# Reordered vector and scalar work in the stick-breaking heads and the memory key/value units that run between them

A Trainium2 kernel in Tile, reviewed for correctness before it was run.

## The reference

~~~python
import math
import jax, jax.numpy as jnp
from jax import lax
import numpy as np
D_MODEL = 1024
BATCH = 1
SEQ = 512
DEPTH = 1
BLOCK = 128
EPS = 1e-6
HEAD_DIM = 64
SWA_Q_HEADS = 8
SWA_KV_HEADS = 2
SWA_WINDOW = 128
N_BUCKETS = 32
MAX_DISTANCE = 128
SB_HEADS = 8
MEM_LEN = 256
MEM_HEADS = 4
MEM_HEAD_DIM = 128
SWA_Q_W = SWA_Q_HEADS * HEAD_DIM
SWA_KV_W = SWA_KV_HEADS * HEAD_DIM
SB_W = SB_HEADS * HEAD_DIM
MEM_W = MEM_HEADS * MEM_HEAD_DIM
N_BRANCH = 3
IN_SPLITS = (SWA_Q_W, SWA_KV_W, SWA_KV_W, SB_W, SB_W, SB_W, MEM_W, N_BRANCH * D_MODEL)
IN_W = sum(IN_SPLITS)
D_FF = -(-8 * D_MODEL // (3 * 256)) * 256
kernel_name = "hybrid_gated_swa_stickbreak_memxattn_swiglu"
def rms_norm(x, g):
    xf = x.astype(jnp.float32)
    y = xf * lax.rsqrt(jnp.mean(xf * xf, axis=-1, keepdims=True) + EPS)
    return (y * g.astype(jnp.float32)).astype(x.dtype)
def t5_bucket(dist):
    max_exact = N_BUCKETS // 2
    d = jnp.maximum(dist, 0)
    df = jnp.maximum(d, 1).astype(jnp.float32)
    large = max_exact + (jnp.log(df / max_exact) / math.log(MAX_DISTANCE / max_exact)
                         * (N_BUCKETS - max_exact)).astype(jnp.int32)
    large = jnp.minimum(large, N_BUCKETS - 1)
    return jnp.where(d < max_exact, d, large)
def swa_sink_attention(q, k, v, sinks, rel_bias):
    B, S, Hq, d = q.shape
    Hkv = k.shape[2]
    G = Hq // Hkv
    nb = S // BLOCK
    qb = q.reshape(B, nb, BLOCK, Hkv, G, d)
    kb = k.reshape(B, nb, BLOCK, Hkv, d)
    vb = v.reshape(B, nb, BLOCK, Hkv, d)
    kband = jnp.concatenate([jnp.concatenate([jnp.zeros_like(kb[:, :1]), kb[:, :-1]], axis=1), kb], axis=2)
    vband = jnp.concatenate([jnp.concatenate([jnp.zeros_like(vb[:, :1]), vb[:, :-1]], axis=1), vb], axis=2)
    scores = jnp.einsum('bnqhgd,bnkhd->bnhgqk', qb, kband).astype(jnp.float32) * (d ** -0.5)
    dist = (jnp.arange(BLOCK)[:, None] + BLOCK) - jnp.arange(2 * BLOCK)[None, :]
    in_win = (dist >= 0) & (dist < SWA_WINDOW)
    bias = rel_bias.astype(jnp.float32)[t5_bucket(dist)]
    bias = bias.transpose(2, 0, 1).reshape(Hkv, G, BLOCK, 2 * BLOCK)
    k_abs = (jnp.arange(nb)[:, None] - 1) * BLOCK + jnp.arange(2 * BLOCK)[None, :]
    mask = in_win[None] & (k_abs >= 0)[:, None, :]
    scores = jnp.where(mask[None, :, None, None], scores + bias[None, None], -jnp.inf)
    sink = sinks.astype(jnp.float32).reshape(Hkv, G)[:, :, None, None]
    m = jnp.maximum(jnp.max(scores, axis=-1, keepdims=True), sink)
    p = jnp.exp(scores - m)
    w = p / (jnp.sum(p, axis=-1, keepdims=True) + jnp.exp(sink - m))
    out = jnp.einsum('bnhgqk,bnkhd->bnqhgd', w.astype(v.dtype), vband)
    return out.reshape(B, S, Hq * d)
def stick_breaking_attention(q, k, v):
    B, S, H, d = q.shape
    nb = S // BLOCK
    outs = []
    for i in range(nb):
        L = (i + 1) * BLOCK
        z = jnp.einsum('bqhd,bkhd->bhqk', q[:, i * BLOCK:L], k[:, :L]).astype(jnp.float32) * (d ** -0.5)
        t = i * BLOCK + jnp.arange(BLOCK)[:, None]
        causal = jnp.arange(L)[None, :] < t
        log_1m = jnp.where(causal, jax.nn.log_sigmoid(-z), 0.0)
        between = lax.cumsum(log_1m, axis=3, reverse=True) - log_1m
        a = jnp.where(causal, jnp.exp(jax.nn.log_sigmoid(z) + between), 0.0)
        outs.append(jnp.einsum('bhqk,bkhd->bqhd', a.astype(v.dtype), v[:, :L]))
    return jnp.concatenate(outs, axis=1).reshape(B, S, H * d)
def memory_cross_attention(q, mk, mv):
    B, S, H, d = q.shape
    z = jnp.einsum('bshd,bmhd->bhsm', q, mk).astype(jnp.float32) * (d ** -0.5)
    w = jax.nn.softmax(z, axis=-1)
    return jnp.einsum('bhsm,bmhd->bshd', w.astype(mv.dtype), mv).reshape(B, S, H * d)
def setup_inputs(seed: int = 0) -> dict:
    key = jax.random.key(seed)
    ks = jax.random.split(key, 20)
    f = jnp.float32
    def w(k, shape, fan_in):
        return jax.random.normal(k, shape, f) * fan_in ** -0.5
    def gain(k, n):
        return 1.0 + 0.01 * jax.random.normal(k, (DEPTH, n), f)
    return {
        "x": jax.random.normal(ks[0], (BATCH, SEQ, D_MODEL), f),
        "mem": jax.random.normal(ks[1], (BATCH, MEM_LEN, D_MODEL), f),
        "ln_mix_pre": gain(ks[2], D_MODEL),
        "ln_mix_post": gain(ks[3], D_MODEL),
        "w_in": w(ks[4], (DEPTH, D_MODEL, IN_W), D_MODEL),
        "swa_sinks": 0.5 * jax.random.normal(ks[5], (DEPTH, SWA_Q_HEADS), f),
        "rel_bias": 0.5 * jax.random.normal(ks[6], (N_BUCKETS, SWA_Q_HEADS), f),
        "ln_mem": gain(ks[7], D_MODEL),
        "w_mem_kv": w(ks[8], (DEPTH, D_MODEL, 2 * MEM_W), D_MODEL),
        "w_branch_swa": w(ks[9], (DEPTH, SWA_Q_W, D_MODEL), SWA_Q_W),
        "w_branch_sb": w(ks[10], (DEPTH, SB_W, D_MODEL), SB_W),
        "w_branch_mem": w(ks[11], (DEPTH, MEM_W, D_MODEL), MEM_W),
        "w_out": w(ks[12], (DEPTH, D_MODEL, D_MODEL), D_MODEL),
        "ln_ffn_pre": gain(ks[13], D_MODEL),
        "ln_ffn_post": gain(ks[14], D_MODEL),
        "w_gate": w(ks[15], (DEPTH, D_MODEL, D_FF), D_MODEL),
        "w_up": w(ks[16], (DEPTH, D_MODEL, D_FF), D_MODEL),
        "w_down": w(ks[17], (DEPTH, D_FF, D_MODEL), D_FF),
    }
def reference(x, mem, ln_mix_pre, ln_mix_post, w_in, swa_sinks, rel_bias, ln_mem, w_mem_kv,
              w_branch_swa, w_branch_sb, w_branch_mem, w_out, ln_ffn_pre, ln_ffn_post,
              w_gate, w_up, w_down):
    B, S, D = x.shape
    M = mem.shape[1]
    split_idx = list(np.cumsum(IN_SPLITS)[:-1])
    h = x
    for l in range(DEPTH):
        u = rms_norm(h, ln_mix_pre[l])
        proj = jnp.einsum('bsd,de->bse', u, w_in[l])
        qa, ka, va, qb, kb, vb, qm, gl = jnp.split(proj, split_idx, axis=-1)
        y_swa = swa_sink_attention(qa.reshape(B, S, SWA_Q_HEADS, HEAD_DIM),
                                   ka.reshape(B, S, SWA_KV_HEADS, HEAD_DIM),
                                   va.reshape(B, S, SWA_KV_HEADS, HEAD_DIM),
                                   swa_sinks[l], rel_bias)
        y_sb = stick_breaking_attention(qb.reshape(B, S, SB_HEADS, HEAD_DIM),
                                        kb.reshape(B, S, SB_HEADS, HEAD_DIM),
                                        vb.reshape(B, S, SB_HEADS, HEAD_DIM))
        mkv = jnp.einsum('bmd,de->bme', rms_norm(mem, ln_mem[l]), w_mem_kv[l])
        mk, mv = jnp.split(mkv, 2, axis=-1)
        y_mem = memory_cross_attention(qm.reshape(B, S, MEM_HEADS, MEM_HEAD_DIM),
                                       mk.reshape(B, M, MEM_HEADS, MEM_HEAD_DIM),
                                       mv.reshape(B, M, MEM_HEADS, MEM_HEAD_DIM))
        g = jax.nn.sigmoid(gl.reshape(B, S, N_BRANCH, D))
        merged = (g[:, :, 0] * jnp.einsum('bse,ed->bsd', y_swa, w_branch_swa[l])
                  + g[:, :, 1] * jnp.einsum('bse,ed->bsd', y_sb, w_branch_sb[l])
                  + g[:, :, 2] * jnp.einsum('bse,ed->bsd', y_mem, w_branch_mem[l]))
        mix = jnp.einsum('bsd,de->bse', merged, w_out[l])
        h = h + rms_norm(mix, ln_mix_post[l])
        u = rms_norm(h, ln_ffn_pre[l])
        a = jax.nn.silu(jnp.einsum('bsd,df->bsf', u, w_gate[l])) * jnp.einsum('bsd,df->bsf', u, w_up[l])
        ffn = jnp.einsum('bsf,fd->bsd', a, w_down[l])
        h = h + rms_norm(ffn, ln_ffn_post[l])
    return h
_drawn_inputs = setup_inputs
def setup_inputs(seed=0):
    import zlib
    import numpy as np
    out = dict(_drawn_inputs(seed))
    spreads = {}
    factors = {'ln_mix_pre': 5.191,
     'ln_mix_post': 35.479,
     'swa_sinks': 37.978,
     'ln_mem': 8.0,
     'ln_ffn_pre': 34.856,
     'ln_ffn_post': 62.54}
    for name, (base, spread) in spreads.items():
        noise = np.random.default_rng([zlib.crc32(name.encode()), seed]).standard_normal(out[name].shape)
        drawn = base * np.exp(spread * noise) if base else spread * noise
        out[name] = __import__('jax').numpy.asarray(drawn.astype(out[name].dtype))
    for name, factor in factors.items():
        out[name] = (out[name] * factor).astype(out[name].dtype)
    return out
~~~

## The kernel before

This version passed the check below.

Parts that the change does not touch are left out, as marked.

~~~python
import math
from contextlib import ExitStack
import numpy as np
import concourse.bass as bass
import concourse.tile as tile
from concourse import mybir
from concourse._compat import with_exitstack
F32 = mybir.dt.float32
F32R = mybir.dt.float32r
BF16 = mybir.dt.bfloat16
AF = mybir.ActivationFunctionType
ALU = mybir.AluOpType
AX = mybir.AxisListType
P = 128
D = 1024
S = 512
M = 256
KC = D // P
NT = S // P
NFF = 22
EPS = 1e-6
NEG = -3.0e38
SWA, SB, MEM = 0, 1, 2
LOAD_AHEAD = 4
SPLIT_AHEAD = 3
WARM = 11
# ... lines 27 to 82 left out
def tile_kernel(ctx, tc, a):
    nc = tc.nc
    base = ctx.enter_context(tc.tile_pool(name="base", bufs=1))
    ckp = ctx.enter_context(tc.tile_pool(name="ckp", bufs=68))
    sm = ctx.enter_context(tc.tile_pool(name="sm", bufs=16))
    psd = ctx.enter_context(tc.tile_pool(name="psd", bufs=2, space=bass.MemoryType.PSUM))
    psa = ctx.enter_context(tc.tile_pool(name="psa", bufs=6, space=bass.MemoryType.PSUM))
    drm = ctx.enter_context(tc.tile_pool(name="drm", bufs=1, space=bass.MemoryType.DRAM))
    first = ExitStack()
    wp = first.enter_context(tc.tile_pool(name="wp", bufs=3))
    cst = first.enter_context(tc.tile_pool(name="cst", bufs=1))
    def ck(name, dt=F32):
        return ckp.tile([P, 512], dt, tag="ck", name=name)
    def small(name, n=4):
        return sm.tile([P, 8], F32, tag="s", name=name)[:, :n]
    def dps(name):
        return psd.tile([P, 512], F32, tag="d", name=name)
    def aps(name):
        return psa.tile([P, 512], F32, tag="a", name=name)
    st = {}
    def split(raw, hi, lo, sign=1.0):
# ... lines 104 to 109 left out
        if "behind" in st:
            after(ins, st["behind"][0])
            after(lows, st["behind"][1])
        return ins
    uid = [0]
    def w_load(src, n):
        uid[0] += 1
        raw = wp.tile([P, 1024], F32, tag="raw", name=f"raw{uid[0]}", bufs=5)
        nc.sync.dma_start(raw[:, :n], src)
        return raw
    def w_split(raw, n):
        uid[0] += 1
        hi = wp.tile([P, 1024], F32R, tag="hi", name=f"hi{uid[0]}", bufs=4)
        lo = wp.tile([P, 1024], F32R, tag="lo", name=f"lo{uid[0]}", bufs=4)
# ... lines 124 to 127 left out
        if "chain" in st:
            after(ins, st["chain"])
        return hi, lo
    dn = Stream(w_load, w_split)
# ... lines 132 to 143 left out
    def after(ins, first):
        dep = mybir.DependencyInfo(mybir.DependencyClass.NoSync, mybir.DependencyReason.DATA)
        tc.add_manual_dep(ins.ins, first.ins.name, dep, reason="order")
    def fn(*args, **kw):
        ins = nc.scalar.activation(*args, **kw)
        for p in pin:
            after(ins, p)
        since.append(ins)
        return ins
    def table(name):
        ins = nc.scalar.preload_act_table_set(name)
        for x in since:
            after(ins, x)
        since.clear()
        pin[:] = [ins]
    def const(name, shape, pool=cst, eng=nc.sync):
        t = pool.tile(shape, F32, name=f"c_{name}")
        eng.dma_start(t[:, :], a[name])
        return t
    eps_t = base.tile([P, 16], F32, name="eps_t")[:, :1]
    nc.vector.memset(eps_t, EPS)
    ones = cst.tile([P, P], F32, name="ones")
# ... lines 166 to 173 left out
    def rstd_of(name, acc, n, bank):
# ... lines 175 to 178 left out
        rb = cst.tile([P, n], F32, name=f"rb_{name}")
# ... lines 180 to 182 left out
    def per_token(name, rb, n, bank):
# ... lines 184 to 186 left out
        rs = cst.tile([P, n // P], F32, name=f"rs_{name}")
# ... lines 188 to 277 left out
    TILE = dict(p1="x", p6="x", p7="x", p4="x", p5="y", p3="y", p2="w")
    SEVEN = ("p1", "p2", "p5", "p6", "p3", "p7", "p4")
# ... lines 280 to 285 left out
        return cols(right[p][k // 2], (k % 2) * 256, 256)
    def q_src(b, n, f, j):
        c = 17 + 8 * b + 4 * f + 2 * n
        return a["w_p"][:, c : c + 2, 4 * j : 4 * j + 4].rearrange("p g k n -> p g (k n)")
    def q_raw(b, n, key, f, j):
        uid[0] += 1
        raw = wp.tile([P, 1024], F32, tag="raw", name=f"qw{uid[0]}", bufs=5)
        nc.sync.dma_start(raw[:, :].rearrange("p (g m) -> p g m", g=2), q_src(b, n, f, j))
        qw[(b, n, key)] = raw
    def q_plus(b, n, key, f, j):
        raw = qw[(b, n, key)]
        nc.gpsimd.dma_start(raw[:, :].rearrange("p (g m) -> p g m", g=2), q_src(b, n, f, j), accum_op=ALU.add)
    def q_got(b, n, p):
        key = {"p5": "s", "p6": "s", "p3": "s", "p7": "t"}.get(p, p)
        def got():
            if (b, n, key) not in qw:
                q_raw(b, n, key, *{"p1": (0, 0), "p2": (0, 1), "p4": (1, 1)}[p])
            raw = qw[(b, n, key)]
            return (raw, -1.0) if p == "p3" else raw
        return got
    def q_sum(b, n, key):
        def add():
            x, y = qw[(b, n, "s")], qw[(b, n, key)]
            nc.vector.tensor_tensor(x[:, :], x[:, :], y[:, :], op=ALU.add)
        return add
    def q_end(b, n, p, ps):
        def done(i, f, src, sign=1.0):
            if b in st.get("sigmoid", ()):
                gate_out(b, n, i, f, src, sign)
                return
            if sign != 1.0:
                t = ck(f"qr{b}{n}")
                nc.scalar.mul(t[:, :], src[:, :], sign)
                src = t
            st.setdefault(("raw", b), []).append((n, i, f, src))
        def join(t, x, y, op, i, f):
            nc.vector.tensor_tensor(t[:, :], x[:, :], y[:, :], op=op)
            done(i, f, t)
        with tc.high_priority():
            if p in ("p1", "p5", "p6"):
                qk[p] = ck(f"qk{p}{b}{n}")
                nc.scalar.copy(qk[p][:, :], ps[:, :])
            elif p == "p3":
                t = qk.pop("p6")
                join(t, t, ps, ALU.subtract, 1, 0)
            elif p == "p7":
                t = qk.pop("p5")
                join(t, t, ps, ALU.subtract, 1, 1)
            elif p == "p2":
                t = ck(f"qj{b}{n}")
                join(t, ps, qk.pop("p1"), ALU.add, 0, 0)
            else:
                done(0, 1, ps, -1.0)
    def quarter(b, n, p):
        def gen(hi, lo):
            if p in ("p1", "p5", "p2"):
                bank = aps if b == MEM and p == "p5" else dps
                qb_[TILE[p]] = bank(f"q{TILE[p]}{b}{n}")
            ps = qb_[TILE[p]]
            for j in range(2):
                for k in range(4):
                    first = p in ("p1", "p5", "p2") and j == 0 and k == 0
                    mm3(
                        ps[:, j * 256 : (j + 1) * 256], cols((hi, lo), (j * 4 + k) * P, P), right_of(p, k), first, k == 3
                    )
                    yield 0.36
            q_end(b, n, p, ps)
        return gen
    def add_quarters(b, n):
        base = len(dn.units)
        for p in SEVEN:
            dn.add(q_got(b, n, p), 1024, quarter(b, n, p))
            if p in ("p6", "p3"):
                dn.on_split(q_sum(b, n, "p1" if p == "p6" else "p2"))
        for key, what, args, back in (
            ("s", q_raw, (1, 0), 5), ("s", q_plus, (1, 1), 3), ("t", q_raw, (1, 0), 5), ("t", q_plus, (0, 0), 3)
        ):
            i = base + SEVEN.index("p5" if key == "s" else "p7") - back
            dn.units[i]["load"].append(lambda w=what, k=key, x=args: w(b, n, k, *x))
    def rights():
        names = ("p6", "p7", "p4")
        for c in range(2):
            for p in names:
                right.setdefault(p, []).append((ck(f"{p}rh{c}", F32R), ck(f"{p}rl{c}", F32R)))
            f = {p: ck(f"f{p}{c}") for p in names}
            for e in range(2):
                k, sl = 2 * c + e, slice(e * 256, (e + 1) * 256)
                x, y = ck(f"fx{k}"), ck(f"fy{k}")
                for t, j in ((x, k), (y, 4 + k)):
                    nc.vector.tensor_tensor(t[:, :], u[j][0].bitcast(F32), u[j][1].bitcast(F32), op=ALU.add)
                t1 = ck(f"ft{k}")
                one = st.setdefault("t1", {})[k] = t1[:, :256]
                nc.vector.tensor_tensor(one, x[:, 256:], x[:, :256], op=ALU.subtract)
                n2 = f["p6"][:, sl]
                nc.vector.tensor_tensor(n2, one, y[:, 256:], op=ALU.subtract)
                for p, t in (("p7", x), ("p4", y)):
                    nc.vector.scalar_tensor_tensor(f[p][:, sl], n2, -1.0, t[:, :256], op0=ALU.mult, op1=ALU.subtract)
                yield
            for p in names:
                h, l = right[p][c]
                split(f[p][:, :], h[:, :], l[:, :])
            yield
    def right_t1():
        for k, t in st["t1"].items():
            split(t, u[k][0][:, 256:], u[k][1][:, 256:])
    def val(h, q):
        def gen(hi, lo):
            if q == 0:
                st["pv"] = [aps(f"pv{h}{t}") for t in range(NT)]
            n = 3 if q < 2 else 2
            for pair in ((0, 1), (2, 3)):
                for i in range(n):
                    k = 3 * q + i
                    for t in pair:
                        x = (u[k][0][:, t * P : (t + 1) * P], u[k][1][:, t * P : (t + 1) * P])
                        one, _ = mm3(
                            st["pv"][t][:, :320], x, cols((hi, lo), i * 320, 320), k == 0, k == KC - 1
                        )
                        if (h, k, t) == (0, 0, 0):
                            after(one, st["proj"])
                        yield 0.41
                if q == 2:
                    for t in pair:
                        with tc.high_priority():
                            vt = v_all[:, t * 640 + h * 320 : t * 640 + (h + 1) * 320]
                            if t % 2 == 0:
                                nc.scalar.copy(vt, st["pv"][t][:, :320])
                            else:
                                nc.vector.tensor_copy(vt, st["pv"][t][:, :320])
        return gen
    v_all = cst.tile([P, NT * 640], F32, name="v_all")
    def vcols(t, lo):
        return v_all[:, t * 640 + lo : t * 640 + lo + 64]
    mu = [None] * KC
    def mem_load():
        st["memT"] = [ck(f"mT{i}") for i in range(4)]
        for i in range(4):
            nc.sync.dma_start(st["memT"][i][:, :], a["memT"][:, 2 * i : 2 * i + 2].rearrange("p k n -> p (k n)"))
    def mem_split():
        acc = None
        for i, x in enumerate(st.pop("memT")):
            h, l = ck(f"mh{i}", F32R), ck(f"ml{i}", F32R)
            for j in range(2):
                sl = slice(j * M, (j + 1) * M)
                k = 2 * i + j
                gained(x[:, sl], g_mem[:, k : k + 1], h[:, sl], l[:, sl])
                mu[k] = (h[:, sl], l[:, sl])
            nc.scalar.activation(x[:, :], x[:, :], AF.Square)
            if acc is None:
                acc = x
            else:
                nc.gpsimd.tensor_tensor(acc[:, :], acc[:, :], x[:, :], op=ALU.add)
        def norm():
            st["mrb"] = rstd_of("m", acc, M, dps)
        dn.later(5.0, norm)
    def mem_keys(i):
        def gen(hi, lo):
            if i % 2 == 0:
                st[("mk", i // 2)] = ck(f"mk{i}")
            t = st[("mk", i // 2)][:, (i % 2) * M : (i % 2 + 1) * M]
            ps = dps(f"pmk{i}")
            for k in range(KC):
                mm3(ps[:, :M], cols((hi, lo), k * P, P), mu[k], k == 0, k == KC - 1)
                yield 0.37
            with tc.high_priority():
                nc.vector.tensor_tensor(t, ps[:, :M], st["mrb"][:, :], op=ALU.mult)
            if i % 2 == 1:
                st[("mks", i // 2)] = parts(f"mks{i // 2}", st[("mk", i // 2)])
        return gen
    def mem_vals(q):
        def gen(hi, lo):
            if q == 0:
                st["pmv"] = [dps(f"pmv{t}") for t in range(2)]
            for i, t in ((0, 0), (1, 0), (0, 1), (1, 1)) if q == 3 else ((0, 0), (0, 1), (1, 0), (1, 1)):
                k = 2 * q + i
                x = (mu[k][0][:, t * P : (t + 1) * P], mu[k][1][:, t * P : (t + 1) * P])
                mm3(st["pmv"][t][:, :], x, cols((hi, lo), i * 512, 512), k == 0, k == KC - 1)
                yield 0.65
                if k == KC - 1:
                    vt = ck(f"mv{t}")
                    with tc.high_priority():
                        nc.scalar.activation(vt[:, :], st["pmv"][t][:, :], AF.Identity, scale=st["mrs"][:, t : t + 1])
                    st[("mvs", t)] = parts(f"mvs{t}", vt)
        return gen
    merged = [None] * 8
    def branch(b, c2, order):
        def gen(hi, lo):
            for i in range(2):
                c = 2 * c2 + i
                g = st[(f"g{b}", c)] if (f"g{b}", c) in st else quart[(b, c)]
                ps = dps(f"br{b}{c}")
                for k in range(4):
                    mm3(ps[:, :], cols((hi, lo), (i * 4 + k) * P, P), y[(b, k)], k == 0, k == 3)
                    yield 0.65
                with tc.high_priority():
                    nc.vector.tensor_tensor(g[:, :], ps[:, :], g[:, :], op=ALU.mult)
                if order == 0:
                    st[("acc", c)] = g
                    continue
                acc = st[("acc", c)]
                if order == 1:
                    nc.vector.tensor_tensor(acc[:, :], acc[:, :], g[:, :], op=ALU.add)
                    continue
                nc.vector.tensor_tensor(acc[:, :], acc[:, :], g[:, :], op=ALU.add)
                h, l = ck(f"mgh{c}", F32R), ck(f"mgl{c}", F32R)
                split(acc[:, :], h[:, :], l[:, :])
                merged[c] = (h, l)
        return gen
    for c in range(8):
        dn.add(a["w_p"][:, c].rearrange("p k n -> p (k n)"), 1024, proj("kb" if c < 4 else "qb", c % 4))
    dn.mark("plain")
    for h in range(2):
        for q in range(3):
            n = 3 if q < 2 else 2
            dn.add(a["w_v"][:, h, 3 * q : 3 * q + n].rearrange("p k n -> p (k n)"), n * 320, val(h, q))
    dn.mark("sb_ready")
    def add_proj(kind, idx, ci):
        src = a["w_p"][:, ci].rearrange("p k n -> p (k n)")
        dn.add(src, 1024, gate(int(kind[1]), idx) if kind[0] == "g" else proj(kind, idx))
    add_proj("ka", 0, 16)
    dn.on_load(mem_load)
    add_proj("qa", 0, 12)
    add_proj("qa", 1, 13)
    dn.on_split(mem_split)
    for i in range(4):
        dn.add(a["w_mk"][:, i].rearrange("p k n -> p (k n)"), 1024, mem_keys(i))
    for q in range(4):
        dn.add(a["w_mv"][:, 2 * q : 2 * q + 2].rearrange("p k n -> p (k n)"), 1024, mem_vals(q))
    add_proj("qa", 2, 14)
    add_proj("qa", 3, 15)
    for b, order in ((SB, 0), (SWA, 1), (MEM, 2)):
        if b == MEM:
            add_quarters(b, 0)
            add_quarters(b, 1)
        else:
            for c in range(8) if b == SB else (0, 1, 4, 5):
                add_proj(f"g{b}", c, 17 + 8 * b + c)
        if b == SWA:
            dn.mark("plain_end")
            add_quarters(b, 1)
        dn.mark(f"gates{b}")
        if b == SB:
            for i in range(4):
                add_proj("qm", i, 8 + i)
        for c2 in range(4):
            dn.add(a["w_br"][:, b, 2 * c2 : 2 * c2 + 2].rearrange("p c k n -> p (c k n)"), 1024, branch(b, c2, order))
        dn.mark(f"branch{b}")
    xraw = []
    def load_x(k0, k1):
        for k in range(k0, k1):
            xk = ck(f"xT{k}")
            nc.sync.dma_start(xk[:, :], a["xT"][:, k, :])
            xraw.append(xk)
    def gain_split(k):
        h, l = ck(f"uh{k}", F32R), ck(f"ul{k}", F32R)
        gained(xraw[k][:, :], g_pre[:, k : k + 1], h[:, :], l[:, :])
        u[k] = (h[:, :], l[:, :])
    FIRST = 3
    PIECE = ((0, 2), (2, 5), (5, 8))
    raws = [wp.tile([P, 1024], F32, tag="raw", name=f"raw_first{i}", bufs=5) for i in range(FIRST)]
    his = [wp.tile([P, 1024], F32R, tag="hi", name=f"hi_first{i}", bufs=4) for i in range(FIRST)]
    los = [wp.tile([P, 1024], F32R, tag="lo", name=f"lo_first{i}", bufs=4) for i in range(FIRST)]
    def first_load(eng, p, some=range(FIRST)):
        k0, k1 = PIECE[p]
        for i in some:
            eng.dma_start(raws[i][:, k0 * P : k1 * P], a["w_p"][:, i, k0:k1].rearrange("p k n -> p (k n)"))
    def first_split(i, p):
        sl = slice(PIECE[p][0] * P, PIECE[p][1] * P)
        split(raws[i][:, sl], his[i][:, sl], los[i][:, sl])
    with tc.manual_schedule():
        idle = cst.tile([P, 512], BF16, name="idle")
        nc.vector.memset(idle[:, :], 0.0)
        pw = dps("warm")
        for i in range(WARM):
            mm(pw[:, :], idle[:, :P], idle[:, :], True, True)
        first_load(nc.scalar, 0, (0,))
        g_pre = const("g_pre", [P, KC], eng=nc.scalar)
        first_load(nc.scalar, 0, (1,))
        first_table = nc.scalar.preload_act_table_set("natural_log_exp_and_others")
        load_x(0, 2)
        first_load(nc.sync, 0, (2,))
        load_x(2, 3)
        first_load(nc.sync, 1)
        load_x(3, 5)
        first_load(nc.sync, 2)
        load_x(5, 8)
        dn.loaded = dn.have = FIRST
        first_split(0, 0)
        gain_split(0)
        for i in range(1, FIRST):
            first_split(i, 0)
        gain_split(1)
        gain_split(2)
        for p in (1, 2):
            for i in range(FIRST):
                first_split(i, p)
            for k in range(*PIECE[p]):
                if u[k] is None:
                    gain_split(k)
        dn.ahead(4, 3)
        gens = [dn.units[i]["mm"](his[i], los[i]) for i in range(FIRST)]
        for k in range(KC + 1):
            for g in gens:
                next(g, None)
        dn.at = FIRST
        xacc = ck("xacc")
        nc.scalar.activation(xacc[:, :], xraw[0][:, :], AF.Square)
        for k in range(1, KC):
            xs = ck(f"xs{k}")
            nc.scalar.activation(xs[:, :], xraw[k][:, :], AF.Square)
            nc.vector.tensor_tensor(xacc[:, :], xacc[:, :], xs[:, :], op=ALU.add)
        while dn.at < 4:
            dn.piece()
        st["rb"] = rstd_of("x", xacc, S, aps)
        for f in st.pop("waiting"):
            f()
    pin[:] = [first_table]
    g_mem = const("g_mem", [P, KC])
    ident = const("ident", [P, P], base)
    sinks = cst.tile([P, 8], F32, name="sinks")
    nc.sync.dma_start(sinks[:, :], a["sinks"].to_broadcast([P, 8]))
    anew = cst.tile([P, 896], F32, name="anew")
    nc.gpsimd.memset(anew[:, :], 0.0)
    left1 = [ck(f"r{i}") for i in range(3)]
    for i, o in ((0, 0), (1, 0), (1, 384), (2, 0)):
        nc.gpsimd.memset(left1[i][:, o : o + 1], 0.0)
    for o in (1, 385):
        nc.gpsimd.tensor_copy(anew[:, o : o + P], ident[:, :])
    def normed(k):
        x = xraw[k]
        nc.vector.scalar_tensor_tensor(
            x[:, :], x[:, :], g_pre[:, k : k + 1], st["rb"][:, :], op0=ALU.mult, op1=ALU.mult
        )
        return tuple(t[:, :] for t in parts(f"n{k}", x))
    un = [normed(k) for k in range(KC)]
    dn.until("plain")
    u[:] = un
    st["whole"] = True
    for f in owed[::4] + owed[1::4] + owed[2::4] + owed[3::4]:
        f()
        dn.run(3.2)
    dn.until("sb_ready")
    def band_bias():
        oh = ck("oh")
        nc.gpsimd.dma_start(oh[:32, :384], a["onehot"])
        rbt = ck("rbt")
        nc.gpsimd.dma_start(rbt[:32, :8], a["rel_bias"])
        wm = ck("wm")
        nc.gpsimd.dma_start(wm[:, :384], a["winmask"])
        rb16 = ck("rb16")
        nc.gpsimd.tensor_copy(
            rb16[:32, :P].rearrange("b (h j) -> b h j", h=8), rbt[:32, :8].unsqueeze(2).to_broadcast([32, 8, 16])
        )
        yield
        ps = aps("pbias")
        mm(ps[:, :384], rb16[:32, :P], oh[:32, :384], True, True)
        row = ck("brow")
        nc.vector.tensor_tensor(row[:, :384], ps[:, :384], wm[:, :384], op=ALU.add)
        scr = drm.tile([8, P * 384], F32, name="bscr")
        nc.gpsimd.dma_start(
            scr[:, :].rearrange("h (j m i) -> (h j) m i", j=16, m=8),
            row[:, :384].unsqueeze(1).to_broadcast([P, 8, 384]),
        )
        out = []
        for i in range(4):
            b = ck(f"bias{i}")
            src = scr[2 * i : 2 * i + 2, 127:383]
            src = bass.AP(src.tensor, src.offset, [[383, P], [P * 384, 2], [1, 256]])
            nc.gpsimd.dma_start(b[:, :].rearrange("p (h k) -> p h k", h=2), src)
            out.append(b)
        yield out
    SEG = [(0, 0, 512), (1, 0, 384), (2, 0, 256), (1, 384, 128)]
    W = [512, 512, 256]
    KEYS = [(1, 384, 128), (2, 0, 256), (1, 0, 384), (0, 0, 512)]
    def pair_out(b, c, ps):
        y[(b, c)] = parts(f"y{b}{c}", ps)
    def sb_head(h):
        c0 = h // 2
        ks, qs, ql = (st[(x, c0, h % 2)] for x in ("kbs", "qbs", "qbl"))
        z = [aps(f"z{h}{i}") for i in range(3)]
        for n in range(NT):
            i, o, w = SEG[n]
            for x, first in ((qs, n < 3), (ql, False)):
                mm(z[i][:, o : o + w], x[:, n * P : (n + 1) * P], ks[:, n * P :], first, x is ql)
        b = [ck(f"b{h}{i}") for i in range(3)]
        for i, o, w in SEG:
            fn(left1[i][:, o + 1 : o + w], z[i][:, o : o + w - 1], AF.Sigmoid, scale=-1.0)
        for i, w in enumerate(W):
            st["chain"] = fn(b[i][:, :w], z[i][:, :w], AF.Sigmoid)
        for i, w in enumerate(W):
            o = 0 if i == 1 else 384
            p = ck(f"p{h}{i}")
            nc.vector.tensor_tensor_scan(p[:, :w], left1[i][:, :w], anew[:, o : o + w], 0.0, op0=ALU.mult, op1=ALU.max)
            nc.vector.tensor_tensor(b[i][:, :w], b[i][:, :w], p[:, :w], op=ALU.mult)
        yield 7.0
        pt = [aps(f"at{h}{i}") for i in range(3)]
        at = [ck(f"a{h}{i}") for i in range(3)]
        for n in (0, 1, 3, 2):
            i, o, _ = SEG[n]
            for j in range(n, NT):
                t, c, _ = KEYS[j]
                last = nc.tensor.transpose(
                    pt[t][:, c + n * P : c + (n + 1) * P], b[i][:, o + (j - n) * P : o + (j - n + 1) * P], ident[:, :]
                )
                after(last, st["product"])
        with tc.high_priority():
            nc.scalar.copy(at[0][:, :], pt[0][:, :])
            nc.vector.tensor_copy(at[1][:, :], pt[1][:, :])
            nc.scalar.copy(at[2][:, :256], pt[2][:, :256])
        yield 3.0
        if h % 2 == 0:
            st["even"] = at
            return
        ys = aps(f"ysb{c0}")
        for j in range(NT - 1, -1, -1):
            t, c, n = KEYS[j]
            for i, x in enumerate((st["even"], at)):
                ins = mm(
                    ys[64 * i : 64 * i + 64, :n], vcols(j, 128 + (2 * c0 + i) * 64), x[t][:, c : c + n], j == 3, j == 0
                )
                after(ins, last)
                last = ins
        pair_out(SB, c0, ys)
    def blocks(t, n):
        return t[n // 2][:, (n % 2) * 256 : (n % 2) * 256 + 256]
    def swa_pair(c, bias):
        hs = (c, c + 4)
        s, w, pt, pts = {}, {}, {}, {}
        for i, h in enumerate(hs):
            qs, ks, kl = st[("qas", c, i)], st[("kas", 0, i)], st[("kal", 0, i)]
            s[h] = [aps(f"s{h}{i}") for i in range(2)]
            for n in range(NT):
                q = slice(n * P, (n + 1) * P)
                if n == 3:
                    kh = ks[:, q].unsqueeze(1).to_broadcast([P, 2, P])
                    klo = kl[:, q].unsqueeze(1).to_broadcast([P, 2, P])
                else:
                    keys = slice(n * P, (n + 2) * P)
                    kh, klo = ks[:, keys], kl[:, keys]
                mm(blocks(s[h], n), qs[:, q], kh, n in (0, 2), False)
                mm(blocks(s[h], n), qs[:, q], klo, False, True)
        for h in hs:
            b = bias[h // 2][:, (h % 2) * 256 : (h % 2) * 256 + 256]
            w[h] = [ck(f"w{h}{i}") for i in range(2)]
            nc.gpsimd.memset(w[h][1][:, 384:], NEG)
            nc.vector.tensor_tensor(w[h][1][:, 256:384], s[h][1][:, 256:384], b[:, :P], op=ALU.add)
            nc.vector.tensor_tensor(w[h][1][:, :256], s[h][1][:, :256], b, op=ALU.add)
            nc.vector.tensor_tensor(
                w[h][0][:, :].rearrange("p (n k) -> p n k", n=2),
                s[h][0][:, :].rearrange("p (n k) -> p n k", n=2),
                b.unsqueeze(1).to_broadcast([P, 2, 256]),
                op=ALU.add,
            )
            nm, den, es = (small(f"{x}{h}") for x in ("nm", "den", "es"))
            for i in range(2):
                nc.vector.tensor_reduce(
                    nm[:, 2 * i : 2 * i + 2], w[h][i][:, :].rearrange("p (n k) -> p n k", n=2), axis=AX.X, op=ALU.max
                )
            nc.vector.tensor_scalar(nm, nm, sinks[:, h : h + 1], -1.0, op0=ALU.max, op1=ALU.mult)
            fn(es, nm, AF.Exp, bias=sinks[:, h : h + 1])
            for n in range(NT):
                x = blocks(w[h], n)
                fn(x, x, AF.Exp, bias=nm[:, n : n + 1], accum_out=den[:, n : n + 1])
            nc.vector.tensor_tensor(den, den, es, op=ALU.add)
            nc.vector.reciprocal(den, den)
            for n in range(NT):
                x = blocks(w[h], n)
                nc.vector.tensor_scalar(x, x, den[:, n : n + 1], None, op0=ALU.mult)
        yield 10.0
        for h in hs:
            pt[h] = [aps(f"pt{h}{i}") for i in range(2)]
            for n in range(NT):
                for e in range(2):
                    j = n + e
                    if j == NT:
                        continue
                    o = (j % 2) * 256 + (1 - e) * P
                    nc.tensor.transpose(pt[h][j // 2][:, o : o + P], blocks(w[h], n)[:, e * P : (e + 1) * P], ident[:, :])
            pts[h] = [ck(f"pts{h}{i}") for i in range(2)]
            nc.vector.tensor_copy(pts[h][0][:, P:], pt[h][0][:, P:])
            nc.scalar.copy(pts[h][1][:, :], pt[h][1][:, :])
        yield 2.0
        ys = aps(f"ysw{c}")
        for j in range(NT):
            o = 0 if j else P
            for i, h in enumerate(hs):
                mm(
                    ys[64 * i : 64 * i + 64, (j - 1) * P + o : (j + 1) * P],
                    vcols(j, i * 64), blocks(pts[h], j)[:, o:], j == 0, j == 3
                )
        pair_out(SWA, c, ys)
    MS = 128 ** -0.5
    def mem_pair(h0):
        hs = (h0, h0 + 1)
        s, w, pt, pts = {}, {}, {}, {}
        for h in hs:
            s[h] = [aps(f"ms{h}{i}") for i in range(2)]
            kt = cols(st[("mks", h // 2)], (h % 2) * M, M)
            for n in range(NT):
                mm3(blocks(s[h], n), cols(st[("qms", h)], n * P, P), kt, n % 2 == 0, True)
        for h in hs:
            w[h] = [ck(f"mw{h}{i}") for i in range(2)]
            nm, den = (small(f"m{x}{h}") for x in ("nm", "den"))
            for i in range(2):
                nc.vector.tensor_reduce(
                    nm[:, 2 * i : 2 * i + 2], s[h][i][:, :].rearrange("p (n k) -> p n k", n=2), axis=AX.X, op=ALU.max
                )
            nc.vector.tensor_scalar(nm, nm, -MS, None, op0=ALU.mult)
            for n in range(NT):
                fn(
                    blocks(w[h], n), blocks(s[h], n), AF.Exp, bias=nm[:, n : n + 1], scale=MS, accum_out=den[:, n : n + 1]
                )
            nc.vector.reciprocal(den, den)
            for n in range(NT):
                x = blocks(w[h], n)
                nc.vector.tensor_scalar(x, x, den[:, n : n + 1], None, op0=ALU.mult)
        yield 7.0
        for h in hs:
            pt[h] = [aps(f"mpt{h}{i}") for i in range(2)]
            for n in range(NT):
                for e in range(2):
                    nc.tensor.transpose(pt[h][e][:, n * P : (n + 1) * P], blocks(w[h], n)[:, e * P : (e + 1) * P], ident[:, :])
            pts[h] = [parts(f"mpts{h}{i}", pt[h][i]) for i in range(2)]
        yield 3.0
        for h in hs:
            ys = aps(f"ym{h}")
            for e in range(2):
                mm3(ys[:, :], cols(st[("mvs", e)], h * P, P), cols(pts[h][e], 0, S), e == 0, e == 1)
            pair_out(MEM, h, ys)
    while "mrb" not in st:
        dn.piece()
    table("sigmoid_and_others")
    sigmoids(SB)
    for h in range(8):
        if h == 0:
            biases = band_bias()
        if h in (0, 2):
            bias = next(biases)
        if h == 2:
            st["mrs"] = per_token("m", st["mrb"], M, aps)
        for us in sb_head(h):
            dn.run(us)
    st.pop("chain")
    dn.until(f"gates{SB}")
    table("natural_log_exp_and_others")
    for c in range(4):
        for us in swa_pair(c, bias):
            dn.run(us)
    for _ in rights():
        dn.run(2.0)
    dn.until("plain_end")
    right_t1()
    dn.until(f"gates{SWA}")
    table("sigmoid_and_others")
    sigmoids(SWA)
    table("natural_log_exp_and_others")
    for h in (0, 2):
        for us in mem_pair(h):
# ... lines 844 to 899 left out
    RIGHT = ("B11", "B21", "T1", "N2", "N22", "T3", "T4")
# ... lines 901 to 904 left out
    def ordered(act, dve):
        if "behind" in st:
            after(act, st["behind"][0])
            after(dve, st["behind"][1])
        return act, dve
    def place(name, t, src, sign=1.0):
# ... lines 911 to 938 left out
    def turn_n2(t):
        n2 = st.pop(("t1", t))
        ins = nc.vector.tensor_tensor(n2[:, :], n2[:, :], turned[t][1][:, :], op=ALU.subtract)
        after(ins, st["behind"][1])
        st[("n2", t)] = n2
        return place("N2", t, n2)
    def turn_n22(t):
        return place("N22", t, turned[t][1], -1.0)
    def turn_late(t, h):
# ... lines 948 to 950 left out
        )
        after(ins, st["behind"][1])
        return place(("T3", "T4")[h], t, b)
    HF = NFF // 2
    NCH = (HF + 1) // 2
# ... lines 956 to 958 left out
    PROD = ("p1", "p5", "p6", "p3", "p7", "p2", "p4")
    AHEAD_A = 3
# ... lines 961 to 968 left out
    def g_raw(n, key, i, j):
        uid[0] += 1
        gw[(n, key)] = fp.tile([P, 1024], F32, tag="raw", name=f"gw{uid[0]}")
# ... lines 972 to 997 left out
    G_BANK = dict(p1="x", p6="x", p7="x", p4="x", p5="y", p3="y", p2="w")
    G_RIGHT = dict(p1="B11", p5="T1", p6="N2", p3="N22", p7="T3", p2="B21", p4="T4")
    def g_end(p, n, ps):
        def snap():
            t = ck(f"g{p}{n}")
            ins = nc.scalar.copy(t[:, :], ps[:, :])
            if "behind" in st:
                after(ins, st["behind"][0])
            gk[(n, p)] = t
        def join(t, x, y, op, i, j):
            ins = nc.vector.tensor_tensor(t[:, :], x[:, :], y[:, :], op=op)
            if "behind" in st:
                after(ins, st["behind"][1])
            act_out(n, i, j, t[:, :256], t[:, 256:])
        if p in ("p1", "p5", "p6"):
# ... lines 1013 to 1061 left out
    BANK = dict(p1="x", p6="x", p7="x", p4="x", p5="y", p3="y", p2="w")
    LAST = 3
# ... lines 1064 to 1075 left out
    def dn_issue(p, c):
        j, h = {"p1": (0, 0), "p5": (0, 1), "p6": (1, 1), "p3": (1, 1), "p7": (0, 1), "p2": (1, 0), "p4": (1, 0)}[p]
        ks = tiles_of(c)
        if p in ("p1", "p5", "p4"):
            n = 512 * len(ks)
            src = a["w_dn"][:, h, j * HF + ks[0] : j * HF + ks[-1] + 1].rearrange("p k n -> p (k n)")
            if p == "p1":
                rr[c] = fp.tile([P, 1024], F32, tag="raw", name=f"r{c}")
# ... lines 1084 to 1180 left out
    fp = ctx.enter_context(tc.tile_pool(name="fp", bufs=9, reuse_waits="tile"))
    def f_split(raw, n):
        uid[0] += 1
        hi = fp.tile([P, 1024], F32R, tag="hi", name=f"hi{uid[0]}", bufs=4)
        lo = fp.tile([P, 1024], F32R, tag="lo", name=f"lo{uid[0]}", bufs=4)
# ... lines 1186 to 1324 left out
def build(arrays):
# ... lines 1326 to 1328 left out
    for name, v in arrays.items():
        ins[f"in_{name}"] = v
        args[name] = nc.dram_tensor(f"in_{name}", v.shape, mybir.dt.from_np(v.dtype), kind="ExternalInput").ap()
    args["out"] = nc.dram_tensor("out_0", (S, D), F32, kind="ExternalOutput").ap()
# ... lines 1333 to 1342 left out
~~~

## The change

The change shortens stalls where the memory key and value products run between the stick-breaking heads. The sigmoids feeding the second scan are issued before the third segment's, so that scan can start earlier. The third memory-key multiply is put ahead of that scan on the vector engine, so its PSUM bank returns sooner. The first memory-value unit finishes one accumulator's two products before it opens the other, which gives the second bank more time to become free.

~~~diff
--- before.py
+++ after.py
@@ -447,17 +447,19 @@
             for k in range(KC):
                 mm3(ps[:, :M], cols((hi, lo), k * P, P), mu[k], k == 0, k == KC - 1)
                 yield 0.37
             with tc.high_priority():
-                nc.vector.tensor_tensor(t, ps[:, :M], st["mrb"][:, :], op=ALU.mult)
+                ins = nc.vector.tensor_tensor(t, ps[:, :M], st["mrb"][:, :], op=ALU.mult)
+            if i == 2:
+                after(st["scan", 1], ins)
             if i % 2 == 1:
                 st[("mks", i // 2)] = parts(f"mks{i // 2}", st[("mk", i // 2)])
         return gen
     def mem_vals(q):
         def gen(hi, lo):
             if q == 0:
                 st["pmv"] = [dps(f"pmv{t}") for t in range(2)]
-            for i, t in ((0, 0), (1, 0), (0, 1), (1, 1)) if q == 3 else ((0, 0), (0, 1), (1, 0), (1, 1)):
+            for i, t in ((0, 0), (1, 0), (0, 1), (1, 1)) if q in (0, 3) else ((0, 0), (0, 1), (1, 0), (1, 1)):
                 k = 2 * q + i
                 x = (mu[k][0][:, t * P : (t + 1) * P], mu[k][1][:, t * P : (t + 1) * P])
                 mm3(st["pmv"][t][:, :], x, cols((hi, lo), i * 512, 512), k == 0, k == KC - 1)
                 yield 0.65
@@ -667,16 +669,18 @@
             i, o, w = SEG[n]
             for x, first in ((qs, n < 3), (ql, False)):
                 mm(z[i][:, o : o + w], x[:, n * P : (n + 1) * P], ks[:, n * P :], first, x is ql)
         b = [ck(f"b{h}{i}") for i in range(3)]
-        for i, o, w in SEG:
+        for i, o, w in (SEG[0], SEG[1], SEG[3], SEG[2]):
             fn(left1[i][:, o + 1 : o + w], z[i][:, o : o + w - 1], AF.Sigmoid, scale=-1.0)
         for i, w in enumerate(W):
             st["chain"] = fn(b[i][:, :w], z[i][:, :w], AF.Sigmoid)
         for i, w in enumerate(W):
             o = 0 if i == 1 else 384
             p = ck(f"p{h}{i}")
-            nc.vector.tensor_tensor_scan(p[:, :w], left1[i][:, :w], anew[:, o : o + w], 0.0, op0=ALU.mult, op1=ALU.max)
+            st["scan", i] = nc.vector.tensor_tensor_scan(
+                p[:, :w], left1[i][:, :w], anew[:, o : o + w], 0.0, op0=ALU.mult, op1=ALU.max
+            )
             nc.vector.tensor_tensor(b[i][:, :w], b[i][:, :w], p[:, :w], op=ALU.mult)
         yield 7.0
         pt = [aps(f"at{h}{i}") for i in range(3)]
         at = [ck(f"a{h}{i}") for i in range(3)]
~~~

## The check

The check is the build for the chip, then a run in the instruction-level simulator with its race detector on. The run must end, and the outputs must be finite and agree with the reference within bounds. The ways it can end:

A. it passes
B. a data race: two accesses to the same memory (SBUF, PSUM or DRAM) that nothing orders, a PSUM bank conflict among them
C. a semaphore race: a wait that different increments can meet, or an increment or clear that is not ordered with a wait and can change what the wait sees
D. deadlock or hang: instructions wait on each other for ever, whether the build finds the cycle, the simulator stops, or the run times out
E. NaN or inf turns up in an output or on the way
F. wrong values: finite, but they differ from the reference by more than the check allows
G. a read of memory that was never written or still holds another tile's data, or an access out of bounds
H. the build refuses the kernel: no space, an operand or instruction that the hardware rules do not allow, or a check of the builder such as low-precision accumulation
I. the chip stops the program with an error

## The review, before the run

**Sigmoid order.** The loop now runs `SEG[0], SEG[1], SEG[3], SEG[2]`. The same four slices of `left1` are written from the same slices of `z`. SEG[1] fills `left1[1][:, 1:384]` and SEG[3] fills columns 385 to 511. Columns 0 and 384 keep the zeros from the memsets. The scan over `left1[1][:, :512]` still depends on both writes, and Tile tracks them. Safe.

**mem_vals order.** For `q == 0` the order becomes (k0,t0), (k1,t0), (k0,t1), (k1,t1). Each `pmv` tile still gets `k == 0` first, so its start flag is the first product in its bank. The two tiles hold separate `psd` banks, so neither flag clears the other's bits. The `psd` slots follow `pmk2` and `pmk3`, and both multiplies release them without needing a `pmv`. Safe.

**Numerics, shapes, races.** No operand, dtype or extent changes. The new edge is NoSync between two vector instructions and removes no data dependency. No new race or unwritten read appears.

**Does the key exist?** `st["scan", 1]` is set in `sb_head`. The loop `while "mrb" not in st` ends about 5 us of product work after `mem_split`. That split runs ahead of unit `qa1`, with `mem_keys(0)` and `mem_keys(1)` still to come before `mem_keys(2)`. Each head consumes about 10 us of stream, so `mem_keys(2)` should finish around the second or third head. A missing key is unlikely.

**The new edge.** `after(x, y)` makes x wait for y, as in `after(last, st["product"])`. So `after(st["scan", 1], ins)` makes an already traced scan wait for a multiply traced later. The other visible uses point back to earlier instructions; this one points forward.

The data path alone shows no cycle. `ins` needs the `pmk2` matmuls, `st["mrb"]` and the weight split. That split is ordered after `st["chain"]`, a sigmoid that precedes the scans and does not need them.

Slots are different. `p = ck(f"p{h}{i}")` takes tag `ck`, and the scan is its first write. For `i == 2`, `i % 2 == 0`, so `st[("mk", i // 2)] = ck(f"mk{i}")` makes a new tile of the same tag `ck`. Its first write is exactly `ins`. Tiles of one tag are first written in the order in which the code writes them.

In the code, the head's order is `b0, b1, b2, p0, p1, p2`. Then comes `yield 7.0`, inside which `dn.run` traces the multiply into `mk2`. If the multiply falls in the 3.0 yield, the `at` tiles come in between as well, with the same result. The scan object must exist before it can be passed to `after`, so `p{h}1` always precedes `mk2` in code order.

The two constraints are:
- tag order: scan 1 (first write of `p{h}1`), then scan 2, then `ins` (first write of `mk2`);
- manual edge: `ins`, then scan 1.

This is a cycle, and having 68 `ck` slots does not remove it, because it concerns order rather than capacity. `tc.high_priority()` raises the multiply's rank among ready work but does not lift the tag order. With `i == 3` the multiply would fill the second half of `mk2`.

The scheduler would reach a point where scan 1 waits for the multiply and the multiply waits its turn behind `p{h}1`. The build should report this as a deadlock before simulation.

**Least trust.** `after(st["scan", 1], ins)` combined with `mk2` being a fresh `ck` tile. The remaining doubt is whether tag order binds when free slots exist. If it does not, the edge is satisfiable and the kernel should pass with unchanged values.

Chances: A 0.26, B 0.01, C 0.01, D 0.67, E 0.01, F 0.01, G 0.01, H 0.02, I 0.00.

Forecast: D

## The result

The version deadlocked.

~~~text
DeadlockException: Deadlock detected!
Tile pmv0_1347 (needed by I-1349, InstMatmult from kernel.py::134) is waiting for a slot of tag 'd' of pool 'psd' (bufs=2); all of that tag's slots are held by pmk2_1217, pmk3_1311.
Tile hi47_1382 (needed by I-1384, InstTensorCopy from kernel.py::105) is waiting for a slot of tag 'hi' of pool 'wp' (bufs=4); all of that tag's slots are held by hi39_1157, hi41_1212, hi43_1307, hi45_1343.
Tile raw54_1577 (needed by I-1578, InstDMACopy from kernel.py::118) is waiting for a slot of tag 'raw' of pool 'wp' (bufs=5); all of that tag's slots are held by raw44_1341, raw46_1380, raw48_1428, raw50_1446, raw52_1476.
If the tiles on a line above must be live at the same time, raise bufs= for their tag or give some of them another tag.
  line 1343, in kernel: nc, ins = build(arrays)
  line 1337, in build: with tile.TileContext(nc) as tc:
~~~

## The repair

A later version passed the same check. Against the failing version:

~~~diff
--- before.py
+++ after.py
@@ -442,21 +442,19 @@
         def gen(hi, lo):
             if i % 2 == 0:
                 st[("mk", i // 2)] = ck(f"mk{i}")
             t = st[("mk", i // 2)][:, (i % 2) * M : (i % 2 + 1) * M]
             ps = dps(f"pmk{i}")
             for k in range(KC):
                 mm3(ps[:, :M], cols((hi, lo), k * P, P), mu[k], k == 0, k == KC - 1)
                 yield 0.37
             with tc.high_priority():
-                ins = nc.vector.tensor_tensor(t, ps[:, :M], st["mrb"][:, :], op=ALU.mult)
-            if i == 2:
-                after(st["scan", 1], ins)
+                st["emptied"] = nc.vector.tensor_tensor(t, ps[:, :M], st["mrb"][:, :], op=ALU.mult)
             if i % 2 == 1:
                 st[("mks", i // 2)] = parts(f"mks{i // 2}", st[("mk", i // 2)])
         return gen
     def mem_vals(q):
         def gen(hi, lo):
             if q == 0:
                 st["pmv"] = [dps(f"pmv{t}") for t in range(2)]
             for i, t in ((0, 0), (1, 0), (0, 1), (1, 1)) if q in (0, 3) else ((0, 0), (0, 1), (1, 0), (1, 1)):
                 k = 2 * q + i
@@ -671,21 +669,23 @@
                 mm(z[i][:, o : o + w], x[:, n * P : (n + 1) * P], ks[:, n * P :], first, x is ql)
         b = [ck(f"b{h}{i}") for i in range(3)]
         for i, o, w in (SEG[0], SEG[1], SEG[3], SEG[2]):
             fn(left1[i][:, o + 1 : o + w], z[i][:, o : o + w - 1], AF.Sigmoid, scale=-1.0)
         for i, w in enumerate(W):
             st["chain"] = fn(b[i][:, :w], z[i][:, :w], AF.Sigmoid)
         for i, w in enumerate(W):
             o = 0 if i == 1 else 384
             p = ck(f"p{h}{i}")
-            st["scan", i] = nc.vector.tensor_tensor_scan(
+            ins = nc.vector.tensor_tensor_scan(
                 p[:, :w], left1[i][:, :w], anew[:, o : o + w], 0.0, op0=ALU.mult, op1=ALU.max
             )
+            if i == 1 and "emptied" in st:
+                after(ins, st["emptied"])
             nc.vector.tensor_tensor(b[i][:, :w], b[i][:, :w], p[:, :w], op=ALU.mult)
         yield 7.0
         pt = [aps(f"at{h}{i}") for i in range(3)]
         at = [ck(f"a{h}{i}") for i in range(3)]
         for n in (0, 1, 3, 2):
             i, o, _ = SEG[n]
             for j in range(n, NT):
                 t, c, _ = KEYS[j]
                 last = nc.tensor.transpose(
~~~

## Which parts matter

Each of these was run through the same check:

- only the part of the repair at lines 451 to 453 (from `ins = nc.vector.tensor_tensor(t, ps[:, :M], st["mrb"][:, :], op=ALU.mu`) of the failing version: passed the check

## Why

The fault is the pair of lines in `mem_keys`:

`if i == 2:`
`after(st["scan", 1], ins)`

`after(x, y)` makes `x` wait for `y`. Here `x` is a scan already traced in `sb_head`. `y` is the multiply that `mem_keys(2)` traces afterwards, when `dn.run` advances the stream between the head's pieces. The edge makes earlier code wait for later code.

Code order is as follows:
1. Scan 1 is the first write of `p{h}1`, a tile of tag `ck`. Scan 2 does the same for `p{h}2`.
2. The multiply `ins` reads `pmk2`. Because `i % 2 == 0`, it is also the first write of a fresh `ck` tile, `mk2`.
3. The multiply of `mem_keys(3)` reads `pmk3` and writes the other half of `mk2`.
4. `mem_vals(0)` opens `pmv0`.

Tile makes first writes of one tag in code order, so `ins` cannot be placed before scan 1. The manual edge says scan 1 cannot be placed before `ins`. Neither can go first. Spare `ck` slots do not help, since this is a question of order. The message has no line for `ck`, so it gives no sign of a full `ck` tag.

The printed lines are the consequences. `pmk2` and `pmk3` come before `pmv0` in code and hold both slots of tag `d`. `pmk2` stays held because `ins` never reads it. `pmk3` stays held because its multiply writes `mk2`, which never gets its slot. `pmv0` is the waiter. With its products stuck, weight tiles are not released, so `hi47` waits for tag `hi` and `raw54` for tag `raw`.

The tool's advice to raise `bufs=` treats the symptom. More `d` slots would leave the cycle in place (not run). `psd` and `psa` already take 2 + 6 slots, which is all eight PSUM banks.

The run of parts decides the repair. Taking only lines 451 to 453 passes. It removes the forward edge and stores the multiply in `st["emptied"]`, which nothing then reads. This cures the fault rather than silencing the check: the cyclic constraint is gone and no data dependency is lost.

The rest of the repair is not needed to pass. The lines `if i == 1 and "emptied" in st:` and `after(ins, st["emptied"])` state a preference again, now backward: a scan traced later waits for a multiply already traced. Tag order and the edge then agree. It is not the same ordering, because the scan already traced when the multiply appears is no longer held.

The swapped sigmoid segments and the `q in (0, 3)` order stayed in the passing part run, so they do not deadlock without the edge. Whether they play a part beside it was not run.

The message does not print the cycle itself. That the edge is responsible is shown by a run. That the return path is the `ck` first-write order follows from Tile's rule and fits both `d` holders, but no run isolates it, and the definitions of `Stream` and `mm3` are left out. Which head's scan carried the edge is not settled either.

## On a chip

The build stops before there is a program, so nothing reaches a chip. The edge is a NoSync ordering between two vector instructions that contradicts the slot order. This rests on the tool message and the code; no run shows what a chip would do with such an order.

## The review in hindsight

The review was right, and named both the edge and the tile. The deciding step was reading the direction of the dependency: "makes an already traced scan wait for a multiply traced later". It then asked what else orders those two instructions. It saw that for `i == 2` the multiply is the first write of a new `ck` tile, so "`p{h}1` always precedes `mk2` in code order". It also noted that the 68 slots do not help and that `tc.high_priority()` does not lift the order.

One step could have been carried further. On the `psd` banks it wrote "both multiplies release them without needing a `pmv`. Safe." That is true of the slots alone, but one of those multiplies is the end of the new edge. Carrying the cycle forward would have predicted the tool's first line: `pmk2` and `pmk3` hold both `d` slots and `pmv0` waits.

Its remaining doubt was whether tag order binds when slots are free. That it binds fits the outcome but is not isolated by any run.

## What to carry to other kernels

When a change adds a manual ordering edge, place both instructions in code order first. If the edge makes the earlier one wait for the later one, look for any rule that already orders them the other way, including the first-write order of tiles that share a tag. Store the earlier instruction and attach the edge when the later one is traced, as the passing version does. A deadlock message may name only the tags that filled up downstream, so ask which reader should have freed the holders and what that reader waits for.
